# A change to a kernel

A Trainium2 kernel in Tile. Each change is traced through the code before it is run; then its result is given, and at the end why.

## The inputs

From the reference program:

~~~python
D_MODEL = 1024
BATCH = 1
SEQ = 2048
DEPTH = 1
GRID_W = 64
CTX_LEN = 256
HEAD_DIM = 64
ATTN_WIDTH = D_MODEL // 2
N_Q_HEADS = ATTN_WIDTH // HEAD_DIM
N_KV_HEADS = N_Q_HEADS // 4
Q_PER_KV = N_Q_HEADS // N_KV_HEADS
KV_WIDTH = N_KV_HEADS * HEAD_DIM
WINDOW = 128
BLOCK = 128
ROPE_BASE = 10000.0
RWKV_WIDTH = D_MODEL // 2
RWKV_HEAD_DIM = 64
RWKV_HEADS = RWKV_WIDTH // RWKV_HEAD_DIM
DECAY_LORA = 32
ICLR_LORA = 32
GATE_LORA = 96
RWKV_IN_WIDTH = 3 * RWKV_WIDTH + DECAY_LORA + ICLR_LORA + GATE_LORA
SHORT_CONV = 3
N_BRANCHES = 2
IN_WIDTH = ATTN_WIDTH + 2 * KV_WIDTH + RWKV_IN_WIDTH + N_BRANCHES * D_MODEL
D_FF = 4 * D_MODEL
N_MOD = 6
NORM_EPS = 1e-6
LNX_EPS = 1e-5 * RWKV_HEAD_DIM
IN_SPLITS = [ATTN_WIDTH, ATTN_WIDTH + KV_WIDTH, ATTN_WIDTH + 2 * KV_WIDTH,
             ATTN_WIDTH + 2 * KV_WIDTH + RWKV_IN_WIDTH]
kernel_name = "hybrid_gqa_rwkv7_dit_block"
_drawn_inputs = setup_inputs
def setup_inputs(seed: int = 0) -> dict:
    key = jax.random.key(seed)
    ks = iter(jax.random.split(key, 32))
    def nrm(shape, s):
        return jax.random.normal(next(ks), shape, jnp.float32) * s
    D = D_MODEL
    L = DEPTH
    conv_base = jnp.asarray([0.25, 1.0, 0.25], jnp.float32)[None, :, None]
    return {
        "x": nrm((BATCH, SEQ, D), 1.0),
        "c": nrm((BATCH, D), 1.0),
        "ctx": nrm((BATCH, CTX_LEN, D), 1.0),
        "c_ctx": nrm((D,), 1.0),
        "w_ada": nrm((L, D, N_MOD * D), 0.5 * D ** -0.5),
        "b_ada": nrm((L, N_MOD * D), 0.02),
        "norm1_g": 1.0 + nrm((L, D), 0.05),
        "w_in": nrm((L, D, IN_WIDTH), D ** -0.5),
        "sink": nrm((L, N_Q_HEADS), 0.5),
        "conv_w": conv_base + nrm((L, SHORT_CONV, RWKV_IN_WIDTH), 0.05),
        "decay_w0": nrm((L, 2, RWKV_WIDTH), 0.5),
        "decay_w2": nrm((L, 2, DECAY_LORA, RWKV_WIDTH), DECAY_LORA ** -0.5),
        "iclr_a0": nrm((L, 2, RWKV_WIDTH), 0.5),
        "iclr_a2": nrm((L, 2, ICLR_LORA, RWKV_WIDTH), ICLR_LORA ** -0.5),
        "gate_g2": nrm((L, GATE_LORA, RWKV_WIDTH), GATE_LORA ** -0.5),
        "k_k": 1.0 + nrm((L, RWKV_WIDTH), 0.1),
        "k_a": 1.0 + nrm((L, RWKV_WIDTH), 0.1),
        "r_k": nrm((L, RWKV_HEADS, RWKV_HEAD_DIM), 0.1),
        "lnx_w": 1.0 + nrm((L, RWKV_WIDTH), 0.05),
        "lnx_b": nrm((L, RWKV_WIDTH), 0.02),
        "w_branch_attn": nrm((L, ATTN_WIDTH, D), ATTN_WIDTH ** -0.5),
        "w_branch_rwkv": nrm((L, RWKV_WIDTH, D), RWKV_WIDTH ** -0.5),
        "w_out": nrm((L, D, D), D ** -0.5),
        "norm2_g": 1.0 + nrm((L, D), 0.05),
        "w_mlp_up": nrm((L, D, D_FF), D ** -0.5),
        "w_mlp_down": nrm((L, D_FF, D), D_FF ** -0.5),
        "norm_f_g": 1.0 + nrm((D,), 0.05),
    }
def setup_inputs(seed=0):
    import zlib
    import numpy as np
    out = dict(_drawn_inputs(seed))
    spreads = {}
    factors = {'ctx': 5.159,
     'norm1_g': 3.713,
     'sink': 8.0,
     'decay_w0': 3.491,
     'decay_w2': 3.727,
     'k_k': 200.0,
     'k_a': 3.036,
     'lnx_w': 64.0,
     'lnx_b': 200.0,
     'norm2_g': 8.0}
    for name, (base, spread) in spreads.items():
        noise = np.random.default_rng([zlib.crc32(name.encode()), seed]).standard_normal(out[name].shape)
        drawn = base * np.exp(spread * noise) if base else spread * noise
        out[name] = jnp.asarray(drawn.astype(out[name].dtype))
    for name, factor in factors.items():
        out[name] = (out[name] * factor).astype(out[name].dtype)
    return out
~~~

## The kernel

This version passes the check below. Parts that the changes do not touch are left out, as marked.

~~~python
from contextlib import ExitStack
import concourse.bass as bass
import concourse.tile as tile
from concourse import mybir
from concourse._compat import with_exitstack
F32 = mybir.dt.float32
F32R = mybir.dt.float32r
BF16 = mybir.dt.bfloat16
AF = mybir.ActivationFunctionType
ALU = mybir.AluOpType
AX = mybir.AxisListType
PSUM = bass.MemoryType.PSUM
DRAM = bass.MemoryType.DRAM
P = 128
D = 1024
KC = D // P
SEQ = 2048
CTX = 256
T = CTX + SEQ
H = 8
NP = 4
C = 64
NCH = T // C
W = 256
NW = T // W
CW = W // C
# ... lines 27 to 32 left out
C_MA, C_LB, C_DL, C_KS, C_ZERO, N_CC = 0, 128, 256, 260, 262, 263
GL8R, GBL = 1024, 256
THIRDS = (((0, 256), (256, 512)), ((1280, 384), (768, 512)), ((1664, 384), (2048, 256)))
@with_exitstack
def tile_hybrid_block(ctx: ExitStack, tc: tile.TileContext, io: dict, out: bass.AP, dbg=None, stop=99):
    nc = tc.nc
    act, dve, pool, pe, sp = nc.scalar, nc.vector, nc.gpsimd, nc.tensor, nc.sync
    dram = ctx.enter_context(tc.tile_pool(name="dram", bufs=1, space=DRAM))
    u_d = dram.tile([14, P, T], F32, name="u_d")
    q_d = dram.tile([NP, P, SEQ], F32, name="q_d")
    k_d = dram.tile([P, T], F32, name="k_d")
    g_d = dram.tile([16, P, SEQ], F32, name="g_d")
    h_d = dram.tile([P, KC, GL8R], F32, name="h_d")
    ka_d = dram.tile([2, NCH, P, NP, C], F32, name="ka_d")
    rho_d = dram.tile([2, NCH, P, NP, C], F32, name="rho_d")
    v_d = dram.tile([2, T, 2, NP, C], F32, name="v_d")
# ... lines 49 to 54 stand in the diff
    pp = const.tile([P, N_PP], F32, name="pp")
    sp.dma_start(out=pp, in_=io["pp"])
    ident = const.tile([P, P], F32, name="ident")
    sp.dma_start(out=ident, in_=io["ident"])
    expo = const.tile([P, 16], F32, name="expo")
    pool.memset(expo, -0.5)
    p12 = ExitStack()
    keep = p12.enter_context(tc.tile_pool(name="keep", bufs=1))
    cc = keep.tile([P, N_CC], F32, name="cc")
    sp.dma_start(out=cc, in_=io["cc"])
# ... lines 65 to 79 left out
    dve.tensor_scalar(out=kaa, in0=col(O_KA, 4), scalar1=-0.5, scalar2=1.0, op0=ALU.mult, op1=ALU.add)
# ... lines 81 to 85 left out
    sp.dma_start(out=cin, in_=io["cT"])
    act.activation(sil, cin, AF.Tanh, scale=0.5)
    dve.scalar_tensor_tensor(out=sil, in0=sil, scalar=1.0, in1=cin, op0=ALU.add, op1=ALU.mult)
    dve.tensor_scalar(out=sil, in0=sil, scalar1=0.5, scalar2=None, op0=ALU.mult)
    w_ada = io["w_ada"].rearrange("(k p) n -> p k n", p=P)
    silr = keep.tile([P, KC, 16, 2], F32, name="silr")
    dve.tensor_copy(silr, sil.unsqueeze(2).broadcast_to([P, KC, 16, 2]))
    def ada_rows(ps, k, wt, n):
        for q in range(4):
            pe.matmul(ps[32 * q:32 * q + 32, :n], silr[:, k], wt[:, q * n:(q + 1) * n], start=True, stop=True,
# ... lines 96 to 102 stand in the diff
        xs = []
        for t in range(t0, t0 + n, P):
            x = xpool.tile([P, D], F32, name="x")
            sp.dma_start(out=x, in_=io["ctx"][t:t + P] if t < CTX else io["x"][t - CTX:t - CTX + P])
# ... lines 107 to 113 stand in the diff
            sp.dma_start(out=wt, in_=w_ada[:, k, 0:2 * D])
            ps = adaps.tile([P, 512], F32, name="mod_ps")
            ada_rows(ps, k, wt, 512)
            if k == 0:
                dve.tensor_copy(rows, ps)
            else:
                dve.tensor_tensor(out=rows, in0=ps, in1=rows, op=ALU.add)
        ps = adaps.tile([P, 4, P], F32, name="mod_ps")
        for j in range(4):
            pe.transpose(ps[:, j], rows[:, j * P:(j + 1) * P], ident)
        for q in range(4):
            dve.tensor_tensor(out=mod1[:, q // 2, q % 2 * 4:q % 2 * 4 + 4], in0=ps[:, :, 32 * q:32 * q + 2],
                              in1=col(O_B + 4 * q, 4).unsqueeze(2).broadcast_to([P, 4, 2]), op=ALU.add)
        dve.scalar_tensor_tensor(out=mod1[:, 1], in0=mod1[:, 1], scalar=1.0,
                                 in1=col(O_G1, KC).unsqueeze(2).broadcast_to([P, KC, 2]),
# ... lines 129 to 134 stand in the diff
    def rstd_of(pl, x, tag, ss=None, sqtag=None, sqbufs=1):
        sq = pl.tile([P, D], BF16, name=f"sq_{tag}", tag=sqtag or f"sq_{tag}", bufs=sqbufs)
        if ss is None:
            ss = pl.tile([P, 1], F32, name=f"ss_{tag}")
            act.activation(sq, x, AF.Square, accum_out=ss)
        pool.tensor_scalar(out=ss, in0=ss, scalar1=1.0 / D, scalar2=1e-6, op0=ALU.mult, op1=ALU.add)
        pool.tensor_tensor(out=ss, in0=ss, in1=expo[:, 0:1], op=ALU.pow)
        return ss
    def split_w(pl, src, n, tag, hb, lb):
        lo = pl.tile([P, n], F32R, name=f"lo_{tag}", bufs=lb)
        hi = pl.tile([P, n], F32R, name=f"hi_{tag}", bufs=hb)
        return hi, lo
    def norm_block(t0, n, tag):
        hi = hpool.tile([P, KC, n], F32R, name=f"hh_{t0}", tag=f"hh{tag}")
        lo = hpool.tile([P, KC, n], F32R, name=f"hl_{t0}", tag=f"hl{tag}")
# ... lines 150 to 170 left out
    def load_w(kind, c0, m):
        lo = wpool.tile([P, KC, P], F32R, name="w_lo")
        hi = wpool.tile([P, KC, P], F32R, name="w_hi")
        raw = wpool.tile([P, KC, P], F32, name="w_raw", bufs=2)
# ... lines 175 to 189 left out
    def rope(ps, t0, n, dst):
        l0 = t0 - CTX
        cs = epool.tile([P, 2, 512], F32, name="cs", bufs=1)
        sp.dma_start(out=cs[:, :, :n], in_=io["rope"][:, :, l0:l0 + n])
# ... lines 194 to 203 left out
    def project(blocks, hs, gs):
        for kind, g, c0, m in gs:
            wh, wl = load_w(kind, c0, m)
# ... lines 207 to 240 left out
    def constants():
        c1 = prep.tile([P, N_C1], F32, name="c1")
        sp.dma_start(out=c1, in_=io["c1"])
        lora = []
        for nm in ("decay_w2", "iclr_a2"):
            wr = prep.tile([96, 2, 512], F32R, name=f"{nm}_r")
            raw = wpool.tile([P, KC, P], F32, name="lraw", tag="w_raw", bufs=2)
            raw = raw[:96].rearrange("p (d a) n -> p d (a n)", d=2)
# ... lines 249 to 254 left out
    def conv(dst, src, g, m, tmp_tag):
        o = O_CONV + 3 * g
        n = dst.shape[-1]
        act.activation(dst, src[:, 1:1 + n], AF.Copy, scale=pp[:m, o + 1:o + 2])
        dve.scalar_tensor_tensor(out=dst, in0=src[:, 0:n], scalar=pp[:m, o:o + 1], in1=dst, op0=ALU.mult, op1=ALU.add)
        dve.scalar_tensor_tensor(out=dst, in0=src[:, 2:2 + n], scalar=pp[:m, o + 2:o + 3], in1=dst,
                                 op0=ALU.mult, op1=ALU.add)
    def halo(t0):
        lo = t0 == 0 or t0 == CTX
        hi = t0 + W == CTX or t0 + W == T
        return lo, hi
    def span(dst, t0):
        zl, zr = halo(t0)
        a, b = (1 if zl else 0), (W + 1 if zr else W + 2)
        if zl:
            pool.memset(dst[:, :, 0:1], 0.0)
        if zr:
            pool.memset(dst[:, :, W + 1:W + 2], 0.0)
        return slice(a, b), slice(t0 - 1 + a, t0 - 1 + b)
# ... lines 274 to 277 left out
    def prepare(t0):
# ... lines 279 to 281 left out
        ul = prep.tile([96, 3, W + 2], F32, name="ul")
        nl = 2 if isc else 3
        to, fr = span(ul[:, :nl], t0)
        for j in range(3):
            sp.dma_start(out=ul[32 * j:32 * j + 32, :2, to], in_=u_d[12, 0:64, fr].rearrange("(j p) t -> p j t", j=2))
        if not isc:
            sp.dma_start(out=ul[:, 2, to], in_=u_d[13, 0:96, fr])
        xw = []
        lw = prep.tile([96, W], F32, name="lw")
        for j in range(2):
            conv(lw, ul[:, j], 12 + j, 96, "lw")
            if j == 0:
                act.activation(lw, lw, AF.Tanh)
            x = prep.tile([96, W], F32R, name=f"xlr{j}")
            act.activation(x, lw, AF.Copy)
            dve.tensor_tensor(out=x[32:64], in0=lw[32:64], in1=x[32:64].bitcast(F32), op=ALU.subtract)
            xw.append(x)
        if not isc:
            sg = prep.tile([96, W], F32, name="sg")
            conv(sg, ul[:, 2], 14, 96, "sg")
            act.activation(sg, sg, AF.Tanh, scale=0.5)
            dve.tensor_scalar(out=sg, in0=sg, scalar1=0.5, scalar2=0.5, op0=ALU.mult, op1=ALU.add)
            sp.dma_start(out=sg_d[:, l0:l0 + W], in_=sg)
        rkv = []
        ssp = prp.tile([P, W // P, H], F32, name="ss_ps", tag="prp")
        for p in range(NP):
            u3 = prep.tile([P, 3, W + 2], F32, name="u3", bufs=2)
            to, fr = span(u3, t0)
            sp.dma_start(out=u3[:, :, to], in_=u_d[p:12:NP, :, fr].rearrange("j p t -> p j t"))
            x3 = prep.tile([P, 3, W], F32, name="x3", bufs=4)
            for j in range(3):
                conv(x3[:, j], u3[:, j], 4 * j + p, P, "x3")
            sq = prep.tile([P, W], F32, name="ksq", bufs=1)
            act.activation(sq, x3[:, 1], AF.Square, scale=col(O_KK + p))
            for i in range(W // P):
                pe.matmul(ssp[:, i, 2 * p:2 * p + 2], sq[:, i * P:(i + 1) * P], c1[:, C_HS:C_HS + 2],
                          start=True, stop=True)
            rkv.append(x3)
        for i in range(W // P):
            vp = prp.tile([P, NP, 2, C], F32, name="vt_ps", tag="prp")
            for p in range(NP):
                pe.transpose(vp[:, p].rearrange("t h c -> t (h c)"), rkv[p][:, 2, i * P:(i + 1) * P], ident)
            vt = prep.tile([P, 2, NP, C], F32, name="vt", bufs=2)
            act.activation(vt.rearrange("t h a c -> t a h c"), vp, AF.Copy)
            sp.dma_start(out=v_d[0, t0 + i * P:t0 + (i + 1) * P], in_=vt)
            back = v_d[1, t0 + i * P:t0 + (i + 1) * P].rearrange("(b t) h a c -> b t h a c", b=2)
            sp.dma_start(out=back[:, ::-1], in_=vt)
        sn = prep.tile([P, W // P, H], F32, name="sn")
        dve.tensor_scalar(out=sn, in0=ssp, scalar1=1e-24, scalar2=None, op0=ALU.max)
        pool.tensor_tensor(out=sn, in0=sn, in1=expo.rearrange("p (a b) -> p a b", b=H), op=ALU.pow)
        snp = prp.tile([H, W], F32, name="snt_ps", tag="prp")
        for i in range(W // P):
            pe.transpose(snp[:, i * P:(i + 1) * P], sn[:, i, :], ident)
        snt = prep.tile([H, W], F32, name="snt")
        act.activation(snt, snp, AF.Copy)
        bon = None if isc else prep.tile([P, NP, W], F32, name="bon")
        for cpl in range(NP // 2):
            nkk, kss = [], []
            for p in (2 * cpl, 2 * cpl + 1):
                nb = prp.tile([P, W], F32, name="nb_ps", tag="prp")
                pe.matmul(nb, c1[:H, C_SEL + p * P:C_SEL + (p + 1) * P], snt, start=True, stop=True)
                kk = prep.tile([P, W], F32, name="kk", bufs=3)
                dve.scalar_tensor_tensor(out=kk, in0=rkv[p][:, 1], scalar=hkk[:, p:p + 1], in1=nb, op0=ALU.mult,
                                         op1=ALU.mult)
                nkk.append(kk)
                kss.append(prep.tile([P, W], F32, name="ks", bufs=3))
            for d in range(2):
                o = (lambda a: a) if d == 0 else rv
                ka = prep.tile([P, CW, 2, C], F32, name="ka", bufs=2)
                rho = prep.tile([P, CW, 2, C], F32, name="rho", bufs=2)
                bk = prep.tile([P, CW, 2, 2, C], F32, name="bk", bufs=2)
                for e in range(2):
                    p = 2 * cpl + e
                    i = d * NP + p
                    r, k, v = rkv[p][:, 0], rkv[p][:, 1], rkv[p][:, 2]
                    kk, ks = nkk[e], kss[e]
                    zz = prp.tile([P, 2, W], F32, name="zz_ps", tag="prp")
                    for j in range(2):
                        pe.matmul(zz[:, j], lora[j][:, d, p * P:(p + 1) * P], xw[j], start=True, stop=True)
                    lam = prep.tile([P, W], F32, name="lam", bufs=2)
                    act.activation(ch(lam), o(ch(zz[:, 0])), AF.Tanh, scale=0.5, bias=hw0[:, i:i + 1])
                    ta = prep.tile([P, W], F32, name="ta", bufs=2)
# ... lines 364 to 387 left out
                pr = slice(2 * cpl, 2 * cpl + 2)
# ... lines 389 to 404 left out
    def norms(blocks):
        return [norm_block(t0, n, "a" if i == 0 else "b") for i, (t0, n) in enumerate(blocks)]
    hs = norms(THIRDS[0])
    for i, wins in enumerate(ready):
        project(THIRDS[i], hs, groups[:20])
        late = [(b, h) for b, h in zip(THIRDS[i], hs) if b[0] >= CTX + GL8R]
        if i + 1 < len(THIRDS):
            project(*zip(*late), groups[20:]) if late else None
        if i + 1 < len(THIRDS):
            hs = norms(THIRDS[i + 1])
        if i == 0:
            c1, lora = constants()
        for w in wins:
            prepare(w * W)
    project(THIRDS[-1], hs, groups[20:])
    p1.close()
    dump("u", u_d[:12]); dump("q", q_d); dump("kT", k_d); dump("vtok", vtok)
    dump("kap", ka_d); dump("rho", rho_d); dump("vv", v_d); dump("bk", bk_d); dump("bon", bon_d)
    dump("pc", pc); dump("sg", sg_d)
    if stop <= 1:
        p12.close()
        return
# ... lines 427 to 433 stand in the diff
    gtp = p2.enter_context(tc.tile_pool(name="gtp", bufs=1, space=PSUM, reuse_waits="tile"))
    oup = p2.enter_context(tc.tile_pool(name="oup", bufs=1, space=PSUM, reuse_waits="tile"))
    atp = p2.enter_context(tc.tile_pool(name="atp", bufs=2, space=PSUM, reuse_waits="tile"))
    WS = 2
    NWIN = NCH // WS
    NU = 2 * WS * NP
    NCC = CTX // C
# ... lines 441 to 447 stand in the diff
        return pl.tile([P, 512], F32, name=name, tag=tag)
    def gram(ga, step, d):
        c = order[d][step]
        u0 = place(step, d)
        ka = rp.tile([P, NP, C], F32, name="kg")
        sp.dma_start(out=ka, in_=ka_d[d, c])
        bk = rp.tile([P, NP, P], F32, name="bkg")
        sp.dma_start(out=bk, in_=bk_d[d, c])
        g = bank(grp, "g", "gr").rearrange("p (a b) -> p a b", b=C)
        for p in range(NP):
            for r in hh:
                pe.matmul(g[r, p], bk[r, p, 0:C], ka[r, p], start=True, stop=True)
        dve.tensor_tensor(out=ga[:, u0:u0 + NP], in0=g[:, 0:NP], in1=strict, op=ALU.mult)
    def inverse(gl):
        au = rp.tile([P, 32, 32], F32, name="au", bufs=1)
        for qd in range(4):
            r = slice(qd * 32, qd * 32 + 32)
            o = qd % 2 * 32
            src = gl[r, :, o:o + 32].rearrange("p u t -> p t u")
            dve.transpose(out=au[r].rearrange("p t (e u) -> p t e u", e=2),
                          in_=src.unsqueeze(2).broadcast_to([32, 32, 2, NU]))
        tn = rp.tile([P, 16, 32], F32, name="tn", bufs=1)
        sp.dma_start(out=tn, in_=io["eye"])
# ... lines 471 to 516 left out
    def before(s):
        d, c = s.d, s.c
        s.ka = rp.tile([P, 2, NP, C], F32, name="ka", bufs=3)
        s.rho = rp.tile([P, NP, C], F32, name="rho", bufs=3)
        bk = rp.tile([P, NP, 2, C], F32, name="bks")
        src = bk_d[d, c].rearrange("p a (b t) -> p a b t", b=2)
        vs = v_d[d, c * C:(c + 1) * C]
        for h, r in enumerate(hh):
            sp.dma_start(out=s.ka[r, h], in_=ka_d[d, c, r])
        sp.dma_start(out=s.rho, in_=rho_d[d, c])
        sp.dma_start(out=bk[0:C], in_=src[0:C])
        for a in range(2):
            sp.dma_start(out=bk[C:P, :, 1 - a], in_=src[C:P, :, a])
        for h in range(2):
            sp.dma_start(out=s.w[hh[1 - h], :, h].rearrange("t u a c -> t u (a c)"),
                         in_=vs[:, h].rearrange("t a c -> t (a c)").unsqueeze(1).broadcast_to([C, 2, NP * C]))
        bh = rp.tile([P, NP, P], F32, name="bh", bufs=1)
        pool.tensor_tensor(out=bh, in0=bk.rearrange("p a b t -> p a (b t)"),
                           in1=pc[:, d, :, c:c + 1].broadcast_to([P, NP, P]), op=ALU.mult)
        tb = bank(auxp, "tb", "aux").rearrange("p (a b) -> p a b", a=NP)
        for p in range(NP):
            pe.transpose(tb[:, p], bh[:, p], ident)
# ... lines 539 to 552 stand in the diff
        for h, r in enumerate(hh):
            pool.tensor_tensor(out=xp[r], in0=w[r, 1, h], in1=pc[r, d, :, c:c + 1].broadcast_to([C, NP, C]), op=ALU.mult)
        cp = chp.tile([P, 2, NP, C], F32, name=f"ch{d}")
        for p in range(NP):
            for h, r in enumerate(hh):
                pe.matmul(cp[r, 0, p], s.ka[:, h, p], w[:, 1, h, p], start=True, stop=True)
        g = rp.tile([P, NP, C], F32, name="g")
        dve.tensor_copy(g, cp[:, 0])
        for p in range(NP):
            for r in hh:
                pe.matmul(cp[r, 0, p], st[r, s.u + p], g[r, p], start=True, stop=True)
        act.activation(w[0:C, 0, 0], cp[0:C, 0], AF.Copy)
        dve.tensor_copy(w[C:P, 0, 1], cp[C:P, 0])
        if nxt is not None:
            for p in range(NP):
                for h, r in enumerate(hh):
                    pe.matmul(cp[r, 0, p], s.bt[:, p, r], w[:, 0, h, p], start=True, stop=True)
            for h, r in enumerate(hh):
                dve.tensor_tensor(out=nxt.w[r, 1, h], in0=xp[r], in1=cp[r, 0], op=ALU.add)
# ... lines 572 to 590 left out
        sp.dma_start(out=y_d[lc], in_=ysb)
# ... lines 592 to 597 left out
    NB = SEQ // P
    nsink = ap_.tile([P, H], F32, name="nsink")
    sinkb = ap_.tile([P, H], F32, name="sinkb")
    sp.dma_start(out=sinkb, in_=io["sink"].partition_broadcast(P))
# ... lines 602 to 607 left out
    sp.dma_start(out=am, in_=io["amask"])
# ... lines 609 to 613 left out
    HB = NB // 4
# ... lines 615 to 619 left out
    def key_span(n):
        q = n // HB * HB
        return max(q - 1, 0), min(q + HB + 1, NB)
    def load_k(at, t0, n):
        for g in range(2):
            for o in range(0, n, 512):
                m = min(512, n - o)
                raw = ap_.tile([P, 512], F32, name="kraw", tag="pT", bufs=3)
# ... lines 628 to 640 left out
    def attention(n):
# ... lines 642 to 651 left out
        lo = max(n - 1, 0)
        hi = min(n + 2, NB)
# ... lines 654 to 691 left out
        ts = ap_.tile([P, 2, NP, P], F32, name="ts", bufs=1)
# ... lines 693 to 719 left out
        sp.dma_start(out=ya_d[:, :, n * P:(n + 1) * P].rearrange("a p t -> p a t"), in_=ob)
    def ada2(m):
# ... lines 722 to 732 left out
        ps = bank(atp, "adt", "at")
        for j in range(2):
            pe.transpose(ps[:, j * P:(j + 1) * P], rows[:, j * P:(j + 1) * P], ident)
        for j in range(2):
            dve.tensor_tensor(out=mod2[:, m, j:KC:2], in0=ps[:, j * P:(j + 1) * P:32],
                              in1=pp[:, O_B + 16 + m * KC + j:O_B + 16 + (m + 1) * KC:2], op=ALU.add)
        yield
    def load_gw(c0):
        lo = gap.tile([P, KC, P], F32R, name="gw_lo", bufs=2)
        hi = gap.tile([P, KC, P], F32R, name="gw_hi", bufs=2)
        raw = gap.tile([P, KC, P], F32, name="gw_raw", bufs=2)
        sp.dma_start(out=raw, in_=w_in[:, :, c0:c0 + P])
        act.activation(hi, raw, AF.Copy)
        pool.tensor_tensor(out=lo, in0=raw, in1=hi.bitcast(F32), op=ALU.subtract)
        return hi, lo
    def load_h(t0):
        hi = gap.tile([P, KC, GBL], F32R, name="gh")
        lo = gap.tile([P, KC, GBL], F32R, name="gl")
        for k in range(0, KC, 2):
            raw = gap.tile([P, 2, GBL], F32, name="graw", bufs=2)
            sp.dma_start(out=raw, in_=h_d[:, k:k + 2, t0:t0 + GBL])
            act.activation(hi[:, k:k + 2], raw, AF.Copy)
            pool.tensor_tensor(out=lo[:, k:k + 2], in0=raw, in1=hi[:, k:k + 2].bitcast(F32), op=ALU.subtract)
        return hi, lo
    def gate(t0, g, hi, lo):
        wh, wl = load_gw(groups[20 + g][2])
        ps = bank(gtp, "gt", "gt")
        gemm(ps, wh, wl, hi, lo, P, GBL)
# ... lines 761 to 766 stand in the diff
    cur = [open_step(0, d) for d in range(2)]
    for d in range(2):
        for h, r in enumerate(hh):
            pool.memset(cur[d].w[r, 1, h], 0.0)
        before(cur[d])
# ... lines 772 to 777 stand in the diff
                nxt = open_step(step + 1, d) if step + 1 < NCH else None
                chain(sts[w], cur[d], nxt)
                cur[d] = nxt
                if nxt is not None:
                    before(nxt)
        if w + AHEAD < NWIN:
            sts.append(window(w + AHEAD))
        if w < NB:
            if w % HB == 0:
                b0, b1 = key_span(w)
                load_k(CTX, CTX + b0 * P, (b1 - b0) * P)
# ... lines 789 to 798 stand in the diff
    if stop <= 2:
        return
    x1_d = dram.tile([SEQ, D], F32, name="x1_d")
    h2_d = dram.tile([SEQ // P, P, KC, P], F32, name="h2_d")
    TB = 512
    dve.scalar_tensor_tensor(out=mod2[:, 2], in0=mod2[:, 2], scalar=1.0, in1=col(O_G2, KC), op0=ALU.add, op1=ALU.mult)
    late = ctx.enter_context(tc.tile_pool(name="late", bufs=1, reuse_waits="tile"))
    gate2 = late.tile([P, D], F32, name="gate2")
    p3 = ExitStack()
    mo = p3.enter_context(tc.tile_pool(name="mo", bufs=1, reuse_waits="tile"))
    mw = p3.enter_context(tc.tile_pool(name="mw", bufs=1, reuse_waits="tile"))
    mb = p3.enter_context(tc.tile_pool(name="mb", bufs=2, reuse_waits="tile"))
    mp = p3.enter_context(tc.tile_pool(name="mp", bufs=2, reuse_waits="tile"))
    mpb = p3.enter_context(tc.tile_pool(name="mpb", bufs=3, space=PSUM, reuse_waits="tile"))
    mtr = p3.enter_context(tc.tile_pool(name="mtr", bufs=2, space=PSUM, reuse_waits="tile"))
    mps = p3.enter_context(tc.tile_pool(name="mps", bufs=2, space=PSUM, reuse_waits="tile"))
    mt2 = p3.enter_context(tc.tile_pool(name="mt2", bufs=1, space=PSUM, reuse_waits="tile"))
    g2 = mb.tile([96, 512], F32, name="g2", bufs=1)
    sp.dma_start(out=g2, in_=io["gate_g2"])
# ... lines 818 to 837 stand in the diff
        yT = mp.tile([P, NP, TB], F32, name="yT", bufs=1)
        for i in range(TB // C):
            sp.dma_start(out=yT[:, :, i * C:(i + 1) * C], in_=y_d[t0 // C + i])
        yn = []
        for i in range(TB // P):
            ps = mtr.tile([P, 512], F32, name="mt")
            for p in range(NP):
                pe.transpose(ps[:, p * P:(p + 1) * P], yT[:, p, i * P:(i + 1) * P], ident)
            y3 = ps.rearrange("p (h c) -> p h c", c=C)
            s1 = mp.tile([P, 2, H], F32, name="s1")
            dve.tensor_reduce(out=s1[:, 0], in_=y3, axis=AX.X, op=ALU.add)
            dve.tensor_scalar(out=s1[:, 0], in0=s1[:, 0], scalar1=-1.0 / C, scalar2=None, op0=ALU.mult)
            yc = mp.tile([P, H, C], F32, name="yc", bufs=4)
            dve.tensor_tensor(out=yc, in0=y3, in1=s1[:, 0].unsqueeze(2).broadcast_to([P, H, C]), op=ALU.add)
            sq = mp.tile([P, H, C], F32, name="ysq", bufs=1)
            act.activation(sq, yc, AF.Square)
            dve.tensor_reduce(out=s1[:, 1], in_=sq, axis=AX.X, op=ALU.add)
            pool.tensor_scalar(out=s1[:, 1], in0=s1[:, 1], scalar1=1.0 / C, scalar2=1e-5 * C, op0=ALU.mult, op1=ALU.add)
            pool.tensor_tensor(out=s1[:, 1], in0=s1[:, 1], in1=expo[:, :H], op=ALU.pow)
            pool.tensor_tensor(out=yc, in0=yc, in1=s1[:, 1].unsqueeze(2).broadcast_to([P, H, C]), op=ALU.mult)
            yn.append(yc.rearrange("p h c -> p (h c)"))
        sgt = mp.tile([96, TB], F32, name="sgt", bufs=1)
        sp.dma_start(out=sgt, in_=sg_d[:, t0:t0 + TB])
        yh = mp.tile([P, NP, TB], F32R, name="yr_h", bufs=1)
        yl = mp.tile([P, NP, TB], F32R, name="yr_l", bufs=1)
        for p in range(NP):
            ps = mtr.tile([P, 512], F32, name="mt")
            for i in range(TB // P):
                pe.transpose(ps[:, i * P:(i + 1) * P], yn[i][:, p * P:(p + 1) * P], ident)
            yw = mp.tile([P, TB], F32, name="yw")
            act.activation(yw, ps, AF.Identity, scale=col(O_LW + p), bias=col(O_LB + p))
            bt = mp.tile([P, TB], F32, name="btile")
            sp.dma_start(out=bt, in_=bon_d[p, :, t0:t0 + TB])
            pool.tensor_tensor(out=yw, in0=yw, in1=bt, op=ALU.add)
            gp = mtr.tile([P, 512], F32, name="mt")
            pe.matmul(gp, g2[:, p * P:(p + 1) * P], sgt, start=True, stop=True)
# ... lines 874 to 886 stand in the diff
        for kh in range(2):
            ps = mt2.tile([P, 4, P], F32, name="mt2")
            hf = mw.tile([P, 4, P], F32, name="h2f", tag="wt", bufs=2)
            for k in range(4):
                pe.transpose(ps[:, k], x[:, (kh * 4 + k) * P:(kh * 4 + k + 1) * P], ident)
            for k in range(4):
                sc, bi = mod2[:, 2, kh * 4 + k:kh * 4 + k + 1], mod2[:, 1, kh * 4 + k:kh * 4 + k + 1]
                if k % 2:
                    act.activation(hf[:, k], ps[:, k], AF.Identity, scale=sc, bias=bi)
                else:
                    dve.tensor_scalar(out=hf[:, k], in0=ps[:, k], scalar1=sc, scalar2=bi, op0=ALU.mult, op1=ALU.add)
            sp.dma_start(out=h2_d[i, :, kh * 4:kh * 4 + 4], in_=hf)
    wo_h = mo.tile([P, KC, D], F32R, name="wo_h")
    wo_l = mo.tile([P, KC, D], F32R, name="wo_l")
    def merge_weights():
# ... lines 902 to 904 left out
        for m, half, dst in ((0, 0.5, gate1), (3, 1.0, (gate2[:, 0:512], gate2[:, 512:D]))):
            for hf in range(2):
                ps = mtr.tile([P, 512], F32, name="mt")
                for k in range(4):
                    dg = mw.tile([P, P], F32, name="dg", tag="x1t", bufs=2)
                    dve.tensor_scalar(out=dg, in0=ident, scalar1=mod2[:, m, hf * 4 + k:hf * 4 + k + 1],
                                      scalar2=half, op0=ALU.mult, op1=ALU.mult)
                    pe.matmul(ps[:, k * P:(k + 1) * P], ones, dg, start=True, stop=True)
                dve.tensor_copy(dst[hf], ps)
        w_out = io["w_out"].rearrange("(k p) n -> p k n", p=P)
        for k in range(KC):
            raw = mw.tile([P, D], F32, name="x1t", bufs=2)
            sp.dma_start(out=raw, in_=w_out[:, k])
            for hf in range(2):
                cs = slice(hf * 512, (hf + 1) * 512)
                dve.tensor_tensor(out=raw[:, cs], in0=raw[:, cs], in1=gate1[hf], op=ALU.mult)
# ... lines 921 to 949 stand in the diff
            for hf in range(2):
                cs = slice(hf * 512, (hf + 1) * 512)
                ps = mps.tile([P, 512], F32, name="mm")
                for k in range(KC):
                    lh, ll = mh[:, k, i * P:(i + 1) * P], ml[:, k, i * P:(i + 1) * P]
                    pe.matmul(ps, lh, wo_h[:, k, cs], start=(k == 0), stop=False)
                    pe.matmul(ps, lh, wo_l[:, k, cs], start=False, stop=False)
                    pe.matmul(ps, ll, wo_h[:, k, cs], start=False, stop=(k == KC - 1))
                dve.tensor_tensor(out=x[:, cs], in0=ps, in1=x[:, cs], op=ALU.add)
            sp.dma_start(out=x1_d[t0 + i * P:t0 + (i + 1) * P], in_=x)
            second_norm(x, tb * (TB // P) + i)
    p3.close()
# ... lines 962 to 964 left out
    p4 = ExitStack()
    hp = p4.enter_context(tc.tile_pool(name="h2", bufs=1, reuse_waits="tile"))
    fd = p4.enter_context(tc.tile_pool(name="fd", bufs=4, reuse_waits="tile"))
    fx = p4.enter_context(tc.tile_pool(name="fx", bufs=1, reuse_waits="tile"))
    fp = p4.enter_context(tc.tile_pool(name="fp", bufs=2, reuse_waits="tile"))
    fw = p4.enter_context(tc.tile_pool(name="fw", bufs=2, reuse_waits="tile"))
    fps = p4.enter_context(tc.tile_pool(name="fps", bufs=3, space=PSUM, reuse_waits="tile"))
    fds = p4.enter_context(tc.tile_pool(name="fds", bufs=5, space=PSUM, reuse_waits="tile"))
# ... lines 973 to 977 left out
    def split_raw(hi, lo, src, gate=None, eng=pool):
        raw = fw.tile(list(hi.shape), F32, name="raw", bufs=2)
        sp.dma_start(out=raw, in_=src)
# ... lines 981 to 984 left out
    def up_weights(fg):
        ws = []
        for j in range(fg * FG, (fg + 1) * FG):
            pl = fx if j % 4 == 3 else fw
            hi, lo = [pl.tile([P, KC, P], F32R, name=f"up_{a}{j % 4}", bufs=1) for a in "hl"]
# ... lines 990 to 992 left out
    def down_weights(fg):
        ws = []
        for j in range(fg * FG, (fg + 1) * FG):
            hi, lo = [fd.tile([P, D], F32R, name=f"dn_{a}") for a in "hl"]
# ... lines 997 to 999 left out
    def begin(hf):
# ... lines 1001 to 1003 left out
        for b, (hh, hl) in enumerate(h2):
            if b:
                up.append(up_weights(1))
            for i in range(TB // P):
                ts = slice(i * P, (i + 1) * P)
# ... lines 1009 to 1023 left out
    def down_tile(first, dn, g, i, acc):
        gh, glo = g
        for nf in range(2):
            cs = slice(nf * 512, (nf + 1) * 512)
# ... lines 1028 to 1040 left out
        sp.dma_start(out=out[0, t0:t0 + P], in_=x)
# ... lines 1042 to 1045 left out
    sp.dma_start(out=gfb, in_=io["gf"].partition_broadcast(P))
# ... lines 1047 to 1049 left out
        def down(fg, dn, g, b, tiles=range(NI)):
# ... lines 1051 to 1082 left out
def layout(inputs):
    import numpy as np
    I = {k: np.asarray(v) for k, v in inputs.items()}
# ... lines 1086 to 1088 left out
    io = {}
# ... lines 1090 to 1094 left out
        io[n] = I[n][0]
# ... lines 1096 to 1099 left out
    conv = []
# ... lines 1101 to 1110 left out
    cc = np.zeros((P, N_CC), f)
# ... lines 1112 to 1135 left out
    row = np.repeat(np.arange(SEQ // 64, dtype=f), 64)
# ... lines 1137 to 1152 left out
def kernel(**inputs):
# ... lines 1154 to 1158 left out
    io = {k[3:]: nc.dram_tensor(k, v.shape, mybir.dt.from_np(v.dtype), kind="ExternalInput").ap()
# ... lines 1160 to 1165 left out
~~~

## The check

Each version is built for the chip and then run in the instruction-level simulator with its race detector on. The run must end, and the outputs must be finite and agree with the reference within bounds. A version can fail by a data race, a semaphore race, a deadlock, NaN or inf, wrong values, a read of memory that it has not written, or a refusal by the build. The simulator fills memory that was never written with NaN and refuses most reads of bytes that still belong to an earlier tile. Tile gives a tile its slot at its first write; tiles of one tag take their slots in the order in which the code first writes them, while other ready work may be reordered; a deadlock over slots is found when the kernel is built.

## Change 1, to the kernel above

~~~diff
--- before.py
+++ after.py
@@ -49,6 +49,7 @@
     bk_d = dram.tile([2, NCH, P, NP, 2 * C], F32, name="bk_d")
     y_d = dram.tile([SEQ // C, P, NP, C], F32, name="y_d")
     ya_d = dram.tile([NP, P, SEQ], F32, name="ya_d")
+    ma_d = dram.tile([KC, P, SEQ], F32, name="ma_d")
     bon_d = dram.tile([NP, P, SEQ], F32, name="bon_d")
     sg_d = dram.tile([96, SEQ], F32, name="sg_d")
     const = ctx.enter_context(tc.tile_pool(name="const", bufs=1))
@@ -96,7 +97,6 @@
                       tile_position=(0, 32 * q))
     p1 = ExitStack()
     prep = p1.enter_context(tc.tile_pool(name="prep", bufs=1, side="right"))
-    epool = p1.enter_context(tc.tile_pool(name="ev", bufs=2, side="right"))
     wpool = p1.enter_context(tc.tile_pool(name="w1", bufs=2, side="right"))
     xpool = p1.enter_context(tc.tile_pool(name="xin", bufs=4, side="right"))
     def load_x(t0, n):
@@ -107,7 +107,7 @@
             xs.append(x)
         return xs
     ahead = load_x(0, 512)
-    with tc.tile_pool(name="ada", bufs=6) as adap, tc.tile_pool(name="adaps", bufs=2, space=PSUM) as adaps:
+    with tc.tile_pool(name="ada", bufs=8) as adap, tc.tile_pool(name="adaps", bufs=2, space=PSUM) as adaps:
         rows = adap.tile([P, 512], F32, name="ada_rows", bufs=1)
         for k in range(KC):
             wt = adap.tile([P, 2 * D], F32, name="ada_w")
@@ -129,6 +129,7 @@
                                  op0=ALU.add, op1=ALU.mult)
     dump("mod1", mod1)
     hpool = p1.enter_context(tc.tile_pool(name="hT", bufs=1))
+    epool = p1.enter_context(tc.tile_pool(name="ev", bufs=2))
     acc = p1.enter_context(tc.tile_pool(name="acc", bufs=3, space=PSUM))
     trp = p1.enter_context(tc.tile_pool(name="trp", bufs=2, space=PSUM))
     prp = p1.enter_context(tc.tile_pool(name="prp", bufs=3, space=PSUM))
@@ -427,7 +428,6 @@
     p2 = ExitStack()
     rp = p2.enter_context(tc.tile_pool(name="rp", bufs=2, reuse_waits="tile"))
     ap_ = p2.enter_context(tc.tile_pool(name="attn", bufs=1, reuse_waits="tile"))
-    gap = p2.enter_context(tc.tile_pool(name="gates", bufs=1, reuse_waits="tile"))
     chp = p2.enter_context(tc.tile_pool(name="chp", bufs=1, space=PSUM, reuse_waits="tile"))
     auxp = p2.enter_context(tc.tile_pool(name="auxp", bufs=1, space=PSUM, reuse_waits="tile"))
     grp = p2.enter_context(tc.tile_pool(name="grp", bufs=1, space=PSUM, reuse_waits="tile"))
@@ -441,7 +441,7 @@
     order = [list(range(NCH)), list(range(NCC - 1, -1, -1)) + list(range(NCH - 1, NCC - 1, -1))]
     hh = (slice(0, C), slice(C, P))
     strict = cc[:, C_MA:C_MA + C].unsqueeze(1).broadcast_to([P, NP, C])
-    incl = cc[:, C_MA + C:C_MA + P].unsqueeze(1).broadcast_to([P, NP, C])
+    incl2 = cc[:, C_MA + C:C_MA + P].unsqueeze(1).unsqueeze(1).broadcast_to([P, 2, 2, C])
     def place(step, d):
         return (step % WS * 2 + d) * NP
     def bank(pl, name, tag):
@@ -539,14 +539,20 @@
         s.bt = rp.tile([P, NP, P], F32, name="bt", bufs=3)
         act.activation(s.bt, tb, AF.Copy)
         s.bm = rp.tile([P, 2, NP, C], F32, name="bm", bufs=3)
-        for h, r in enumerate(hh):
-            g = bank(auxp, "gb", "aux").rearrange("p (b a t) -> p b a t", b=2, a=NP)
-            q = hh[1 - h]
-            for p in range(NP):
-                pe.matmul(g[:, 0, p], bk[r, p].rearrange("p b t -> p (b t)"), s.rho[r, p], start=True, stop=True)
-                pe.matmul(g[q, 1, p], bk[r, p, 1 - h], s.ka[r, h, p], start=True, stop=True)
-            dve.tensor_tensor(out=s.bm[:, h], in0=g[:, 0], in1=incl, op=ALU.mult)
-            dve.tensor_tensor(out=s.ka[q, h], in0=g[q, 1], in1=strict[q], op=ALU.mult)
+        for e in range(0, NP, 2):
+            pr = slice(e, e + 2)
+            g = bank(auxp, "gb", "aux").rearrange("p (b a t) -> p b a t", b=4, a=2)
+            for p in range(e, e + 2):
+                for h, o in ((0, 0), (0, 1), (1, 0), (0, 2), (1, 2), (1, 1)):
+                    r, q = hh[h], hh[1 - h]
+                    if o < 2:
+                        pe.matmul(g[hh[o], h, p - e], bk[r, p, o], s.rho[r, p], start=True, stop=True)
+                    else:
+                        pe.matmul(g[q, 2, p - e], bk[r, p, 1 - h], s.ka[r, h, p], start=True, stop=True)
+            dve.tensor_tensor(out=s.bm[:, :, pr], in0=g[:, 0:2], in1=incl2, op=ALU.mult)
+            for h in range(2):
+                q = hh[1 - h]
+                dve.tensor_tensor(out=s.ka[q, h, pr], in0=g[q, 2], in1=strict[q, 0:2], op=ALU.mult)
     def chain(st, s, nxt):
         d, c, w = s.d, s.c, s.w
         xp = rp.tile([P, NP, C], F32, name="xp")
@@ -761,6 +767,38 @@
         ob = gap.tile([P, GBL], F32, name="gob", bufs=2)
         act.activation(ob, ps[:, :GBL], AF.Tanh, scale=0.5)
         sp.dma_start(out=g_d[g, :, t0:t0 + GBL], in_=ob)
+    def branch_weights(brp, raw_of):
+        hi = brp.tile([P, NP, D], F32R, name="wa_h")
+        lo = brp.tile([P, NP, D], F32R, name="wa_l")
+        w = io["w_branch_attn"].rearrange("(h a c) n -> h c a n", h=2, a=NP)
+        for j in range(KC):
+            cs = slice(j * P, (j + 1) * P)
+            raw = raw_of([P, NP, P])
+            for h, r in enumerate(hh):
+                sp.dma_start(out=raw[r], in_=w[h, :, :, cs])
+            act.activation(hi[:, :, cs], raw, AF.Copy)
+            pool.tensor_tensor(out=lo[:, :, cs], in0=raw, in1=hi[:, :, cs].bitcast(F32), op=ALU.subtract)
+        return hi, lo
+    def branch(brp, raw_of, wa, t):
+        ts = slice(t * GBL, (t + 1) * GBL)
+        hi = brp.tile([P, NP, GBL], F32R, name="ya_h")
+        lo = brp.tile([P, NP, GBL], F32R, name="ya_l")
+        for a in range(0, NP, 2):
+            raw = raw_of([P, 2, GBL])
+            sp.dma_start(out=raw, in_=ya_d[a:a + 2, :, ts].rearrange("a p t -> p a t"))
+            act.activation(hi[:, a:a + 2], raw, AF.Copy)
+            pool.tensor_tensor(out=lo[:, a:a + 2], in0=raw, in1=hi[:, a:a + 2].bitcast(F32), op=ALU.subtract)
+        for j in range(KC):
+            cs = slice(j * P, (j + 1) * P)
+            gt = brp.tile([P, GBL], F32, name="gt", bufs=2)
+            sp.dma_start(out=gt, in_=g_d[j, :, ts])
+            ps = bank(gtp, "gt", "gt")
+            for k in range(NP):
+                pe.matmul(ps[:, :GBL], wa[0][:, k, cs], hi[:, k], start=(k == 0), stop=False)
+                pe.matmul(ps[:, :GBL], wa[0][:, k, cs], lo[:, k], start=False, stop=False)
+                pe.matmul(ps[:, :GBL], wa[1][:, k, cs], hi[:, k], start=False, stop=(k == NP - 1))
+            dve.scalar_tensor_tensor(out=gt, in0=gt, scalar=1.0, in1=ps[:, :GBL], op0=ALU.add, op1=ALU.mult)
+            sp.dma_start(out=ma_d[j, :, ts], in_=gt)
     gate_work = [(t0, g) for t0 in range(0, GL8R, GBL) for g in range(16)]
     AHEAD = 3
     sts = [window(w) for w in range(AHEAD)]
@@ -772,6 +810,9 @@
     load_k(0, 0, CTX)
     hs = None
     mods = (x for m in range(4) for x in ada2(m))
+    pg = ExitStack()
+    gap = pg.enter_context(tc.tile_pool(name="gates", bufs=1, reuse_waits="tile"))
+    done = 0
     for w in range(NWIN):
         for step in range(w * WS, w * WS + WS):
             for d in range(2):
@@ -789,10 +830,19 @@
             attention(w)
             for _ in range(3):
                 next(mods, None)
-            for t0, g in gate_work[4 * w:4 * w + 4]:
+            for t0, g in gate_work[6 * w:6 * w + 6]:
                 if g == 0:
                     hs = load_h(t0)
                 gate(t0, g, *hs)
+        if w == 11:
+            pg.close()
+            brp = p2.enter_context(tc.tile_pool(name="branch", bufs=1, reuse_waits="tile"))
+            def raw_of(shape):
+                return brp.tile(shape, F32, name="raw", tag="raw", bufs=2)
+            wa = branch_weights(brp, raw_of)
+        while w >= 11 and done < min(2 * (w - 11) + 2, w // 2 if w < NB else SEQ // GBL):
+            branch(brp, raw_of, wa, done)
+            done += 1
     p2.close()
     p12.close()
     dump("y", y_d); dump("ya", ya_d)
@@ -818,20 +868,12 @@
     def split(dh, dl, src):
         act.activation(dh, src, AF.Copy)
         pool.tensor_tensor(out=dl, in0=src, in1=dh.bitcast(F32), op=ALU.subtract)
-    w_br = [io["w_branch_attn"], io["w_branch_rwkv"]]
-    def load_branch(b, j):
-        lo = mb.tile([P, NP, P], F32R, name=f"br_lo{b}", bufs=2)
-        hi = mb.tile([P, NP, P], F32R, name=f"br_hi{b}", bufs=2)
-        raw = mb.tile([P, NP, P], F32, name="br_raw", bufs=2)
-        w = w_br[b][:, j * P:(j + 1) * P]
-        if b == 0:
-            w = w.rearrange("(h a c) n -> h c a n", h=2, a=NP)
-            for h in range(2):
-                sp.dma_start(out=raw[h * C:h * C + C], in_=w[h])
-        else:
-            sp.dma_start(out=raw, in_=w.rearrange("(a p) n -> p a n", p=P))
-        act.activation(hi, raw, AF.Copy)
-        pool.tensor_tensor(out=lo, in0=raw, in1=hi.bitcast(F32), op=ALU.subtract)
+    def load_branch(j):
+        lo = mb.tile([P, NP, P], F32R, name="br_lo")
+        hi = mb.tile([P, NP, P], F32R, name="br_hi")
+        raw = mb.tile([P, NP, P], F32, name="br_raw")
+        sp.dma_start(out=raw, in_=io["w_branch_rwkv"][:, j * P:(j + 1) * P].rearrange("(a p) n -> p a n", p=P))
+        split(hi, lo, raw)
         return hi, lo
     def rwkv_out(tb):
         t0 = tb * TB
@@ -874,13 +916,6 @@
             dve.tensor_tensor(out=yw, in0=gp, in1=yw, op=ALU.mult)
             split(yh[:, p], yl[:, p], yw)
         return yh, yl
-    def attn_out(tb):
-        yah = mb.tile([P, NP, TB], F32R, name="ya_h", bufs=1)
-        yal = mb.tile([P, NP, TB], F32R, name="ya_l", bufs=1)
-        yar = mp.tile([P, NP, TB], F32, name="yT", bufs=1)
-        sp.dma_start(out=yar, in_=ya_d[:, :, tb * TB:(tb + 1) * TB].rearrange("a p t -> p a t"))
-        split(yah, yal, yar)
-        return yah, yal
     def second_norm(x, i):
         ss = rstd_of(mw, x, "n2")
         dve.tensor_scalar(out=x, in0=x, scalar1=ss, scalar2=None, op0=ALU.mult)
@@ -921,29 +956,28 @@
             act.activation(wo_h[:, k], raw, AF.Copy)
             (pool, dve)[k % 2].tensor_tensor(out=wo_l[:, k], in0=raw, in1=wo_h[:, k].bitcast(F32), op=ALU.subtract)
     blocks = (1, 0, 2, 3)
-    br = [rwkv_out(blocks[0]), attn_out(blocks[0])][::-1]
+    br = rwkv_out(blocks[0])
     for at, tb in enumerate(blocks):
         t0 = tb * TB
         mh = mo.tile([P, KC, TB], F32R, name="m_h", bufs=1)
         ml = mo.tile([P, KC, TB], F32R, name="m_l", bufs=1)
         for j in range(KC):
             gt = mb.tile([P, 2, TB], F32, name="gt")
-            for b in range(2):
-                sp.dma_start(out=gt[:, b], in_=g_d[b * KC + j, :, t0:t0 + TB])
-            for b, (sh, sl) in enumerate(br):
-                wh, wl = load_branch(b, j)
-                ps = mpb.tile([P, 512], F32, name="mb")
-                for k in range(NP):
-                    pe.matmul(ps, wh[:, k], sh[:, k], start=(k == 0), stop=False)
-                    pe.matmul(ps, wh[:, k], sl[:, k], start=False, stop=False)
-                    pe.matmul(ps, wl[:, k], sh[:, k], start=False, stop=(k == NP - 1))
-                dve.scalar_tensor_tensor(out=gt[:, b], in0=gt[:, b], scalar=1.0, in1=ps, op0=ALU.add, op1=ALU.mult)
+            sp.dma_start(out=gt[:, 0], in_=ma_d[j, :, t0:t0 + TB])
+            sp.dma_start(out=gt[:, 1], in_=g_d[KC + j, :, t0:t0 + TB])
+            wh, wl = load_branch(j)
+            ps = mpb.tile([P, 512], F32, name="mb")
+            for k in range(NP):
+                pe.matmul(ps, wh[:, k], br[0][:, k], start=(k == 0), stop=False)
+                pe.matmul(ps, wh[:, k], br[1][:, k], start=False, stop=False)
+                pe.matmul(ps, wl[:, k], br[0][:, k], start=False, stop=(k == NP - 1))
+            dve.scalar_tensor_tensor(out=gt[:, 1], in0=gt[:, 1], scalar=1.0, in1=ps, op0=ALU.add, op1=ALU.mult)
             dve.tensor_tensor(out=gt[:, 0], in0=gt[:, 0], in1=gt[:, 1], op=ALU.add)
             split(mh[:, j], ml[:, j], gt[:, 0])
         if at == 0:
             merge_weights()
         if at + 1 < len(blocks):
-            br = [rwkv_out(blocks[at + 1]), attn_out(blocks[at + 1])][::-1]
+            br = rwkv_out(blocks[at + 1])
         for i in range(TB // P):
             x = mw.tile([P, D], F32, name="x1t", bufs=2)
             sp.dma_start(out=x, in_=io["x"][t0 + i * P:t0 + (i + 1) * P])
~~~

### Trace

1. Hunks in order.
- `ma_d` added in DRAM, [8, 128, 2048].
- `epool` leaves the right side and reopens after the `ada` block; `ada` bufs go from 6 to 8.
- `gap` is no longer opened at the head of `p2`.
- `incl` becomes `incl2`, [P, 2, 2, 64].
- The Gram block in `before` is rewritten: bank `aux` viewed as [b=4, a=2, t=64], six matmuls per `p`, writing `s.bm` and `s.ka`.
- New `branch_weights` and `branch`: pool `brp`, tags `wa_h`, `wa_l`, `ya_h`, `ya_l`, `gt`, `raw`, PSUM `gtp`, reads of `ya_d` and `g_d`, writes of `ma_d`.
- `gap` opens in `pg` before the window loop.
- Gate work is 6 per window; at `w == 11` `pg` closes and `brp` opens.
- Phase 3: `load_branch` handles only the RWKV weight, `attn_out` is removed, `gt[:, 0]` loads from `ma_d`.

2. `ada` space. `ada_w` is [P, 2048] fp32, 8 KiB, so 8 slots take 64 KiB instead of 48. `epool` is no longer live beside it and `hpool` opens later. The total cannot be formed, since `prep` and `ev` sizes lie partly in omitted lines. `epool` is used by name in `rope`, which is called from `project`, after the new opening.

3. Values of the new Gram block. `hh = (0:64, 64:128)`. The old code computed `g[:, 0, p] = bk[r, p](b t)^T rho[r, p]`: output partitions 0:64 from b=0 and 64:128 from b=1. The new `g[hh[o], h, p - e]` from `bk[r, p, o]` splits that into halves o=0 and o=1, with slot b=h. `s.bm[:, :, pr]` is [P, 2(h), 2(p), 64] and matches `g[:, 0:2]` and `incl2`. The o=2 case writes `g[q, 2, p - e]`, and `s.ka[q, h, pr]` reads `g[q, 2]`. h=0 fills partitions 64:128 and h=1 fills 0:64, so nothing unwritten is read, and b=3 is untouched. The arithmetic is equal to the old block.

4. Written-bits. Every matmul has `start=True, stop=True` and nothing accumulates. A later start clears bits only, so earlier columns keep their data for the VectorE reads.

5. Row tiles. The operands start at partition `r`, so h=0 is row tile 0 and h=1 is row tile 64, with K=64. In the old code `bank(auxp, "gb", "aux")` was allocated inside `for h`, so each tile received one row tile only. With `auxp` at bufs=1, the h=1 tile waited for the release of the h=0 tile, and so for its VectorE reads. That wait goes with the removed block: one tile `g` now takes both values of h.

6. The sequence for p=0, e=0, all in one 2 KiB bank (column = b·128 + a·64):
- (0,0): rows 0:64, out partitions 0:64, columns 0:64.
- (0,1): rows 0:64, out 64:128, columns 0:64.
- (1,0): rows 64:128, out 0:64, columns 128:192.
- (0,2): rows 0:64, out 64:128, columns 256:320.
- (1,2): rows 64:128, out 0:64, columns 256:320.
- (1,1): rows 64:128, out 64:128, columns 128:192.
Then p=1 begins with (0,0): rows 0:64, out 0:64, columns 64:128.

7. Does this order keep different row tiles off the same bank × quadrant? For neighbours it does: each adjacent pair either shares the row tile or writes opposite partition halves. At distance two it does not. (0,0) and (1,0) both write quadrants 0–1 from row tiles 0 and 64. (0,2) and (1,1) both write quadrants 2–3 from different row tiles. (1,2) and the next (0,0) both write quadrants 0–1. At distance three, (0,1) and (1,1) share quadrants 2–3.

8. Is distance two enough separation? The Trainium skill, "TensorE: Matmul & The Clock Gate", states that matmuls start and end in program order, but that matmuls on different array tiles run concurrently, starting a few nanoseconds apart. (0,0) uses tile (0,0), (0,1) tile (0,64) and (1,0) tile (64,0). These are three distinct tiles, so (1,0) need not wait for (0,0) to drain. The Trainium skill, "PSUM — Partial Sum Buffer", states that software must synchronise different row tiles on one bank, and that two such writes into one bank × quadrant raise the collision error at 4 or more columns. These writes have 64 columns, and disjoint columns do not exempt them.

9. What orders them? Tile gives two TensorE instructions queue order only, and between these matmuls no other engine reads `g`, so no semaphore lies between them. In `gram` and `chain` the row half `r` always writes output half `r` (`g[r, p]`, `cp[r, 0, p]` from `st[r, ...]`), so a quadrant sees only one row tile there. The new block is the first printed place where two row tiles of one tiling mode write one quadrant of one tile. The conflict arises in `before(cur[0])`, ahead of the window loop, and again at every step.

10. Gate schedule. `gate_work` has 4 × 16 = 64 items. At 6 per window, w=0..9 cover 60 and w=10 takes 60:64. At w=11 the slice 66:72 is empty. `pg.close()` therefore follows the last `gap` use among the printed lines. The body of `ada2` is left out, so its pool is not visible; 3 `next` calls over 11 windows give 33 pulls.

11. `branch` schedule, NWIN=18, NB=16. The limits are: w=11 min(2,5)=2, w=12 min(4,6)=4, w=13 min(6,6)=6, w=14 min(8,7)=7, w=15 min(10,7)=7, w=16 min(12,8)=8. Block t reads `ya_d` tokens of attention blocks 2t and 2t+1. At w=13 t=5 needs blocks 10 and 11, at w=14 t=6 needs 12 and 13, and at w=16 t=7 needs 14 and 15. All are traced earlier. `g_d[j, :, ts]` for tokens below 1024 comes from `gate`, done by w=10, and the rest from `project(..., groups[20:])` in phase 1. All 8 blocks × 8 `j` of `ma_d` are written before phase 3 reads them.

12. `brp` space: `wa` 2 × 16 KiB, `ya` 2 × 4 KiB, `gt` 2 KiB and `raw` 4 KiB make 46 KiB. `gap` held 8+8+8+8+8+4+2 = 46 KiB, so it fits in the freed range. `raw` tiles are each consumed before the next but one is written, so two slots cannot deadlock. The 12-matmul group on `ps[:, :GBL]` starts only at `k == 0`.

13. Phase 3. `gt[:, 0]` already holds (1+tanh)·branch from `ma_d`, `gt[:, 1]` is formed as before, and `br[0]`, `br[1]` are `yh`, `yl`. The weight layout `(h a c) n -> h c a n` matches the removed `load_branch(0, j)`.

14. Weighing. Values, coverage and space close as far as printed. The fault is in steps 5–9: `pe.matmul(g[hh[o], h, p - e], ...)` puts row tiles 0 and 64 into the same bank and quadrants with only queue order between them. The interleave separates neighbours but not pairs two apart. The forecast is a PSUM bank conflict in the first `before` call. Some chance remains that the detector treats the intervening matmul as ordering, or that the builder refuses the pattern first.

Verdict before the run: it fails with a data race (chance of passing: 40 in 100).

### Result

The version failed with a data race.

~~~text
PsumBankConflict: PSUM bank conflict (core 0): PE WRITE(gb_10094) and the earlier PE WRITE(gb_10094) both use PSUM bank 2, partitions 0-31, and nothing orders them: the earlier instruction is PE instruction #4521 and engine PE is only synchronized with PE instructions through #4520. PSUM collision: two Tensor Engine matmuls from different row tiles (stationary operands at SBUF partitions 0 and 64, tiling mode 64x64) write the same PSUM bank quadrant (partitions 0-63 and 0-63) without ordering. The PE array runs different row tiles of one tiling mode concurrently; on trn2 this is NRT error 1004 (PSUM_COLLISION) at 4 or more fp32 columns per matmul and silently wrong sums at 1-2 columns.
Prior Instruction I-10095 :  PE Matmult wait:S[Activation_49]>=926 out=[dt.float32@gb_10094_set:[[512, 64], [1, 64]]] in=[dt.float32@rho_10074_set:[[256, 64], [1, 64]], dt.float32@bks_10075_set:[[512, 64], [1, 64]]] start_tensor_calc=True stop_tensor_calc=True tile_size=(64, 64) tile_position=(0, 0) 
Current Instruction I-10097 :  PE Matmult wait:S[DMAHW7_49]>=1168 out=[dt.float32@gb_10094_set+128:[[512, 64], [1, 64]]] in=[dt.float32@rho_10074_set+16384:[[256, 64], [1, 64]], dt.float32@bks_10075_set+32768:[[512, 64], [1, 64]]] start_tensor_calc=True stop_tensor_calc=True tile_size=(64, 64) tile_position=(64, 0) 
~~~

## Trying a fix

Steps 5 to 9 found this. The message's prior I-10095, tile_position (0, 0), is `(0,0)`, and I-10097 at +128, position (64, 0), is `(1,0)`; #4521 is unordered past #4520. Each row tile needs its own bank: `aux` for `h` = 0, `gr` for `h` = 1.

~~~diff
--- before.py
+++ after.py
@@ -442,5 +442,5 @@
     hh = (slice(0, C), slice(C, P))
     strict = cc[:, C_MA:C_MA + C].unsqueeze(1).broadcast_to([P, NP, C])
-    incl2 = cc[:, C_MA + C:C_MA + P].unsqueeze(1).unsqueeze(1).broadcast_to([P, 2, 2, C])
+    incl = cc[:, C_MA + C:C_MA + P].unsqueeze(1).broadcast_to([P, NP, C])
     def place(step, d):
         return (step % WS * 2 + d) * NP
@@ -540,18 +540,17 @@
         act.activation(s.bt, tb, AF.Copy)
         s.bm = rp.tile([P, 2, NP, C], F32, name="bm", bufs=3)
-        for e in range(0, NP, 2):
-            pr = slice(e, e + 2)
-            g = bank(auxp, "gb", "aux").rearrange("p (b a t) -> p b a t", b=4, a=2)
-            for p in range(e, e + 2):
-                for h, o in ((0, 0), (0, 1), (1, 0), (0, 2), (1, 2), (1, 1)):
-                    r, q = hh[h], hh[1 - h]
-                    if o < 2:
-                        pe.matmul(g[hh[o], h, p - e], bk[r, p, o], s.rho[r, p], start=True, stop=True)
-                    else:
-                        pe.matmul(g[q, 2, p - e], bk[r, p, 1 - h], s.ka[r, h, p], start=True, stop=True)
-            dve.tensor_tensor(out=s.bm[:, :, pr], in0=g[:, 0:2], in1=incl2, op=ALU.mult)
-            for h in range(2):
-                q = hh[1 - h]
-                dve.tensor_tensor(out=s.ka[q, h, pr], in0=g[q, 2], in1=strict[q, 0:2], op=ALU.mult)
+        g = [bank(pl, "gb", tag).rearrange("p (b a t) -> p b a t", b=2, a=NP)
+             for pl, tag in ((auxp, "aux"), (grp, "gr"))]
+        for p in range(NP):
+            for h, o in ((0, 0), (0, 1), (1, 0), (0, 2), (1, 2), (1, 1)):
+                r, q = hh[h], hh[1 - h]
+                if o < 2:
+                    pe.matmul(g[h][hh[o], 0, p], bk[r, p, o], s.rho[r, p], start=True, stop=True)
+                else:
+                    pe.matmul(g[h][q, 1, p], bk[r, p, 1 - h], s.ka[r, h, p], start=True, stop=True)
+        for h in range(2):
+            q = hh[1 - h]
+            dve.tensor_tensor(out=s.bm[:, h], in0=g[h][:, 0], in1=incl, op=ALU.mult)
+            dve.tensor_tensor(out=s.ka[q, h], in0=g[h][q, 1], in1=strict[q], op=ALU.mult)
     def chain(st, s, nxt):
         d, c, w = s.d, s.c, s.w
~~~

Each bank now receives one row tile, and its 2 · 4 · 64 = 512 columns fill it exactly. No bank is added, because both tags exist. No `gr` tile should be held past `window`, so slots should be free. The Gram values match the passing kernel. What remains is a second fault that the first hid. Chance of passing: 83 in 100.

The patched version passed the check.

The patched version passed, so the collision is gone and no other fault showed. It was not run on a chip. It cures the fault: each row tile has its own bank, and their interleave stays. Given up are `incl2`, the blocks of two `p`, and the independence of the `gr` slot, which `before` now shares with `gram`. The forecast's "held past `window`" reasons about left-out lines; the build found no slot deadlock.

## Why change 1 failed

The Trainium skill, "PSUM — Partial Sum Buffer", gives the rule: different row tiles may not write one bank × quadrant together, and software must synchronise them. A chip is harmed whenever such a pair overlaps: error 1004 from 4 columns up, and these write 64 (not run on a chip).

Before the change, `g` was allocated inside `for h, r in enumerate(hh)`, and the `h=1` tile waited for the VectorE reads of the `h=0` tile.

The trace in hindsight. Steps 5 to 9 decided it: step 7 named the pair (0,0) and (1,0).

False: step 7, "At distance three, `(0,1)` and `(1,1)`": they are four apart. Step 9, "the row half `r` always writes output half `r`": `chain` also feeds `cp[r, 0, p]` from `s.ka[:, h, p]`, all 128 partitions; `dve.tensor_copy(g, cp[:, 0])` separates that group from the next. Step 9, "no semaphore lies between them": I-10097 waits on `DMAHW7_49`, which does not order it after I-10095. Step 10, "11 windows give 33 pulls": 12 windows, so 36 pulls, precede `pg.close()`.

Settled: the build accepts the pattern, and an intervening matmul is no ordering. That the message arose in the first `before` call is only likely. Steps 2, 10, 11 and 12 rested partly on left-out lines; the patched version's pass showed no fault there.

To carry over. When a change moves a PSUM tile's allocation out of a loop over partition halves, or reorders matmuls whose operands span fewer than 128 partitions, list the operand start partition and output quadrants of every matmul into that tile, and compare all pairs, not only neighbours. Two row tiles of one tiling mode on one bank × quadrant need a wait on completion, an explicit drain or separate tiles.
